# A change to a kernel

A Trainium2 kernel in raw Bass. Each change is traced through the code before it is run; then its result is given, and at the end why.

## The inputs

From the reference program:

~~~python
D_MODEL = 1024
BATCH = 1
SEQ = 256
DEPTH = 1
CHUNK = 64
D_POOL = D_MODEL // 2
POOL_WINDOWS = (2, 4, 8, 16)
POOL_GROUPS = len(POOL_WINDOWS)
POOL_GROUP_DIM = D_POOL // POOL_GROUPS
D_CONV = D_MODEL // 2
CONV_WIDTH = 3
D_IN = D_POOL + 3 * D_CONV + 2 * D_MODEL
N_KEYS = 128
N_EXPERTS = N_KEYS * N_KEYS
PEER_HEADS = 8
PEER_QUERY_DIM = 256
PEER_HALF = PEER_QUERY_DIM // 2
PEER_TOPK = 16
PEER_TOKEN_BLOCK = 128
RMS_EPS = 1e-6
HEAD_DIM = 64
MIX_WIDTH = D_MODEL
RWKV_WIDTH = MIX_WIDTH // 2
MOBA_WIDTH = MIX_WIDTH - RWKV_WIDTH
RWKV_HEADS = RWKV_WIDTH // HEAD_DIM
MOBA_HEADS = MOBA_WIDTH // HEAD_DIM
DECAY_LORA = max(32, int(round(1.8 * D_MODEL ** 0.5 / 32)) * 32)
AAA_LORA = max(32, int(round(1.8 * D_MODEL ** 0.5 / 32)) * 32)
GATE_LORA = max(32, int(round(0.6 * D_MODEL ** 0.8 / 32)) * 32)
RWKV_LN_EPS = 64e-5
RWKV_PROJ = 3 * RWKV_WIDTH + DECAY_LORA + AAA_LORA + GATE_LORA
MOBA_PROJ = 3 * MOBA_WIDTH
IN_COLS = RWKV_PROJ + MOBA_PROJ
TOP_K = 4
def setup_inputs(seed=0):
    out = dict(first_inputs(seed))
    for name, value in second_inputs(seed + 1).items():
        if name != "x":
            out[name + "_2"] = value
    return out
def setup_inputs(seed=0):
    import zlib
    import numpy as np
    out = dict(_drawn_inputs(seed))
    spreads = {}
    factors = {'pool_scale': 2.718,
     'norm1_g_2': 3.817,
     'rwkv_w_up_2': 8.0,
     'rwkv_k_k_2': 36.216,
     'rwkv_k_a_2': 3.604,
     'rwkv_ln_g_2': 38.848,
     'rwkv_ln_b_2': 64.0,
     'q_norm_g_2': 6.982,
     'k_norm_g_2': 7.706,
     'b_router_2': 45.304,
     'b_gate_up_2': 64.0,
     'b_down_2': 190.288,
     'norm2_g_2': 8.0}
    for name, (base, spread) in spreads.items():
        noise = np.random.default_rng([zlib.crc32(name.encode()), seed]).standard_normal(out[name].shape)
        drawn = base * np.exp(spread * noise) if base else spread * noise
        out[name] = __import__('jax').numpy.asarray(drawn.astype(out[name].dtype))
    for name, factor in factors.items():
        out[name] = (out[name] * factor).astype(out[name].dtype)
    return out
~~~

## The kernel

This version passes the check below. Parts that the changes do not touch are left out, as marked.

~~~python
from contextlib import ExitStack
import numpy as np
import concourse.bass as bass
from concourse import mybir
F32 = mybir.dt.float32
U32 = mybir.dt.uint32
I32 = mybir.dt.int32
ALU = mybir.AluOpType
ACT = mybir.ActivationFunctionType
AX_X = mybir.AxisListType.X
P = 128
D = 1024
T = 256
TT = T // P
KD = D // P
CW = 256
# ... lines 17 to 31 left out
NH = 8
HD = 64
CL = 32
NC = T // CL
LN_EPS = 64e-5
NE = 32
TOPE = 4
CAP = 64
# ... lines 40 to 45 left out
MBANK = ((4, 5), (6, 7))
V_BANK = (4, 5)
GRAM_BANK = (4, 0)
FG_BANK = (4, 5, 2, 3)
Y_BANK = (0, 1, 4, 5)
# ... lines 51 to 76 left out
    for tt in range(TT):
# ... lines 78 to 124 left out
def first_slots():
    at = {"sum": 0, "norm": 1, "gain": 2, "norm1": 3, "xn": 4, "xres": 5, "turn": 6, "msq": 20, "msum": 21, "rms": 22, "qk": 23, "mscore0": 24, "soft": 26,
          "exp": 27, "prob0": 28, "prob1": 28, "mturn0": 30, "mturn1": 31, "att": 33,
          "mixl": 23, "loin": 24, "lora": 26, "sigw": 27, "scan": 29, "mixk": 29, "ksum": 31, "kn": 31, "exps": 32, "mixr": 32,
          "kmod": 33, "rkk": 34, "bonus": 35, "gup": 36, "mixv": 36, "kk": 37, "tilde": 38, "bon": 39, "tok": 40,
          "gram0": 42, "gram1": 43, "nt": 44, "aff": 40, "z1": 64, "wu": 65, "phi0": 71, "phi1": 72, "q2": 78, "yp": 79,
          "ys": 82, "ln1": 88, "ln2": 90, "ln3": 91, "tn0": 99, "tn1": 100, "norm2": 100, "route": 104, "wr": 8, "more": 8}
# ... lines 132 to 146 left out
rw5.0 rw5.1 exps mixr kmod rw6.0 rw6.1 rkk rw7.0 bonus rw7.1 mixv gup kk mb0.0 mb0.1 tilde mb1.0 mb1.1 bon mb2.0 mb2.1 aff mb3.0 mb3.1 msq
mb4.0 mb4.1 msum rms mb5.0 qk mb5.1 tok mscore0 gram0 mscore1 gram1 nt soft pow1 exp pow2 prob0 prob1 mturn0 pow3 mturn1 pow4 att pow5
om0 z1 om1 wu fg0 fg1 fg2 fg3 phi0 om2 st0 phi1 st1 om3 st2 q2 yp st3 ys ln1 ln2 ln3 or0 or1 or2 or3 tn0 norm2 tn1 route""".split()
# ... lines 150 to 190 left out
def build(nc, xd, stream, colsd, matsd, rowsd, badad, expert_uv, w_gate_up, w_down, bias_moe, out):
    with ExitStack() as ctx:
        def sb(name, shape, dt=F32):
            return ctx.enter_context(nc.sbuf_tensor(name, shape, dt))
        def sem(name):
            return ctx.enter_context(nc.semaphore(name))
        ring = sb("ring", [P, SLOTS, CHUNK])
        xres = sb("xres", [P, TT, D])
        gates_mats = sb("gates_mats", [P, 2 * D + N_MATS])
        gates = gates_mats[:, 0:2 * D].rearrange("p (a d) -> p a d", a=2)
        mats = gates_mats[:, 2 * D:2 * D + N_MATS]
        cols = sb("cols", [P, N_COLS])
        modcols = sb("modcols", [P, 4, KD])
        evcols = sb("evcols", [P, 2, KD])
        ident = sb("ident", [P, P])
        ones = sb("ones", [P, P])
        headblk = sb("headblk", [P, P])
        mask_st = sb("mask_st", [P, 2, CL])
        mask_ts = sb("mask_ts", [P, CL])
        ident_c = sb("ident_c", [P, CL])
        ident2 = sb("ident2", [P, HD])
        late = sb("late", [P, 2 * P])
        before = late[:, 0:P]
        iota_slot = late[:, P:2 * P]
        peer_w = sb("peer_w", [P, 1, 4])
        iota16 = sb("iota16", [P, TOPK])
        iota_e = sb("iota_e", [P, NE + 1])
        bias_of = sb("bias_of", [P, CAP])
        brow_r = sb("brow_r", [P, NE])
        stat = sb("stat", [P, 16])
        picks = sb("picks", [P, TT, NE])
        AR = 24256
        arena = sb("arena", [P, AR])
        psum = ctx.enter_context(nc.psum_tensor("psum", [P, 8, 512], F32))
# ... lines 225 to 256 left out
        S = area(4096, TT, HP, NK)
# ... lines 258 to 267 left out
        sel_f = area(14400, 2, PAIR * TOPK)
        diag = area(19584, 4, 64)
        peer_i = area(19904, TT, HK).bitcast(U32)
        peer_h = late[:].rearrange("p (a k) -> p a k", a=TT)
        ada_sum = area(0, 2, 4, CW)
        brow = gates_mats[:, 512:2048].rearrange("p (i c) -> p i c", i=N_PARTS)
# ... lines 274 to 279 stand in the diff
        full_ts = peer_g[:, 0, :]
        def tiles(at0, at1, *dims):
            return [area(at0, *dims), area(at1, *dims)]
        xn3 = tiles(0, 17536, D)
        hT3 = tiles(3584, 18560, KD, P)
        mk = area(1024, 4, T)
# ... lines 286 to 291 left out
        sc = [area(7168, NH, P), area(17536, NH, T)]
# ... lines 293 to 303 left out
        gg = tiles(14208, 13312, 4, P)
        bon = tiles(14720, 13824, 4, P)
        bt = tiles(15232, 14336, 4, P)
        kt_ = tiles(15744, 14848, 4, P)
        ar = tiles(16256, 15360, 4, 2, P)
        restart = tiles(0, 11024, P)
        tok = tiles(3584, 3072, 4, W2)
        wu = tiles(5632, 5120, NH, P)
        gr = tiles(6656, 6144, 2, NH, 2 * CL)
        nts = tiles(7680, 7168, NH, CL)
        si = tiles(7936, 7424, NH, 2, CL)
        pw_t = tiles(8448, 7936, NH, CL)
        az = tiles(8704, 8192, NH, 2, HD)
        phi = tiles(11776, 11264, P // CL, 4, HD)
        qt = tiles(9728, 9216, 4, P)
        yT = tiles(15232, 14336, 4, P)
        dn = tiles(5632, 7168, 4, P)
        dsq = tiles(6144, 7680, 4, P)
        drs = tiles(6656, 8192, 4, P)
        ga_t = tiles(7680, 6656, 512)
        state_a = [mats[:, 256 * i:256 * i + 256].rearrange("p (a b) -> p a b", a=4) for i in range(2)]
        states = [area(256 * i, 4, HD) for i in range(3)] + [state_a[0], state_a[1], state_a[0], area(16896, 4, HD),
                                                            area(20096, 4, HD)]
# ... lines 327 to 353 left out
        shifted_col = peer_g[:, 0, 4 * NC:4 * NC + 15].unsqueeze(2)
# ... lines 355 to 362 left out
        vec_step = sem("vec_step")
# ... lines 364 to 425 left out
        tok_mm = sem("tok_mm")
        tok_ready = sem("tok_ready")
# ... lines 428 to 443 left out
        st_out = sem("st_out")
        ys_mm = sem("ys_mm")
        ys_out = sem("ys_out")
        ln_mm = sem("ln_mm")
        ln_sq = sem("ln_sq")
        ln_norm = sem("ln_norm")
        y_done = sem("y_done")
# ... lines 451 to 508 left out
        def last_pass_place(q):
            return ((NE - 1) * E_PAIRS + q) % PLACES
        def further_passes(eng, work):
            eng.wait_ge(count_ready, 1)
            count = eng.value_load(most_i[0:1, 0:1], min_val=0, max_val=T)
            with eng.If(count > CAP):
# ... lines 515 to 520 stand in the diff
            for tt in range(TT):
                sp.dma_start(xres[:, tt, :], xd[tt * P:(tt + 1) * P, :]).then_inc(loaded_x[tt], 16)
            sp.dma_start(cols[:], colsd).then_inc(loaded_c, 16)
            held = {}
            for n in LOADS:
                if C_MB + N_GATHER <= n < C_MB + N_GATHER + GR:
# ... lines 527 to 576 left out
        def _(pool):
# ... lines 578 to 597 left out
            make(pool.memset(stat[:, 6:7], EPS))
            make(pool.memset(stat[:, 7:8], LN_EPS))
            make(number(iota_e[:], [[1, NE + 1]]))
            make(number(bias_of[:], [[0, CAP]], by_row=1))
            hb = headblk[:].rearrange("p (b c) -> p b c", b=2)
            make(keep(hb, ones[:].rearrange("p (b c) -> p b c", b=2), [[-HD, 2], [0, HD]], ALU.is_ge, by_row=1))
            make(keep(hb, hb, [[HD, 2], [0, HD]], ALU.is_ge, base=HD - 1, by_row=-1))
# ... lines 605 to 633 left out
        def _(act):
            norms = [0]
            def deviation(tt, to=2):
                norms[0] += 1
                act.wait_ge(ms_ready, norms[0])
                act.activation(stat[:, to + tt:to + tt + 1], stat[:, tt:tt + 1], ACT.Sqrt).then_inc(std_ready, 1)
            def tile_turned(n, dst, tt, banks, scale=None, bias=None):
                for j in range(2):
                    act.wait_ge(turned[n], 2 * tt + j + 1)
                    ts = slice(tt * P, (tt + 1) * P)
                    src = psum[:, banks[j], :].rearrange("p (a t) -> p a t", a=4)
                    if scale is None:
                        act.copy(dst[:, 4 * j:4 * j + 4, ts], src).then_inc(hT_ready[n], 4)
                    else:
                        for i in range(4):
                            k = 4 * j + i
                            act.activation(dst[:, k, ts], src[:, i, :], ACT.Identity, scale=scale(k),
                                           bias=bias(k)).then_inc(hT_ready[n], 1)
# ... lines 652 to 655 left out
            for k in range(KD):
                act.wait_ge(turned[0], k // 2 + 1)
                act.activation(hT[:, k, :], psum[:, 4 + k // 2, k % 2 * T:k % 2 * T + T], ACT.Copy,
                               scale=col("g_mix", k)).then_inc(hT_ready[0], 1)
# ... lines 660 to 663 left out
            act.dma_start(brow_r[:], rowsd[:, 2 * D:2 * D + NE].to_broadcast([P, NE])).then_inc(loaded_p, 16)
            act.wait_ge(consts, 1)
            def modulation(i):
                act.wait_ge(mod_mm, i + 1)
                part = ADA_PARTS[i]
                if part in (2, 5):
                    for h in range(2):
                        if part == 2:
                            act.copy(gates[:, 0, 512 * h:512 * h + 512], psum[:, 2 + h, :]).then_inc(mod_out, 1)
                        else:
                            rows = slice(CAP * h, CAP * h + CAP)
# ... lines 675 to 679 left out
            for n in range(N_Z):
# ... lines 681 to 688 left out
                if n == 6:
                    act.wait_ge(p_ready, 1)
                    act.dma_start(gffn, rowsd[:, 0:D].to_broadcast([P, D])).then_inc(loaded_rows, 16)
                if 0 < ADA_AT.get(n, 0) < 5:
                    modulation(ADA_AT[n] - 1)
                if ADA_AT.get(n) == 4:
                    act.wait_ge(group_mm, 1)
                    for g in range(POOL_G):
                        act.activation(aT[:, g, :], psum[:, GROUP_BANK[g], (g % 2) * T:(g % 2) * T + T], ACT.Copy,
                                       scale=col("pool_scale", g)).then_inc(a_ready, 1)
# ... lines 699 to 718 left out
            def gate_exp(g):
                act.wait_ge(exp_in, g + 1)
                tt, h, n = GROUPS[g]
                at = slice(h * TOPK, (h + n) * TOPK)
                act.activation(peer_g[:, tt, at], peer_g[:, tt, at], ACT.Exp).then_inc(exp_out, 1)
            def weight(c):
# ... lines 725 to 731 left out
                act.activation(peer_w[:, 0, c % 4:c % 4 + 1], one, ACT.Copy,
                               scale=peer_g[:, tt, k:k + 1]).then_inc(weight_step, 1)
# ... lines 734 to 736 left out
                act.activation(diag[:, c % 4, :], ident2[:], ACT.Copy,
                               scale=peer_w[:, 0, c % 4:c % 4 + 1]).then_inc(diag_ready, 1)
            def attention(tt):
                a, b = tt * P, (tt + 1) * P
                nk = tt + 1
                B0, B1 = MBANK[tt]
                for q, dst in enumerate((mq[tt], mk[:, :, a:b], mv[:, tt, :].rearrange("p (a t) -> p a t", a=4))):
                    yield "mb%d.1" % (2 * q + 1)
                    act.wait_ge(chunk_done, AT["mb", MB_ORDER[2 * q + 1], tt] + 1)
# ... lines 746 to 751 stand in the diff
                act.activation(mrs[tt], mrs[tt], ACT.Exp, scale=-0.5).then_inc(m_norm, 1)
                yield "exp"
                act.wait_ge(mexp_in, tt + 1)
                for h in range(NH):
                    act.activation(sc[tt][:, h, :], sc[tt][:, h, :], ACT.Exp, scale=float(HD) ** -0.5,
                                   bias=mx[:, 0, h:h + 1], accum_out=mx[:, 1, h:h + 1]).then_inc(mexp_out, 1)
# ... lines 758 to 766 left out
            def mixer(tt):
# ... lines 768 to 773 left out
                for j in range(1 if tt else 2):
                    act.wait_ge(turned[2], 2 * tt + j + 1)
                    src = psum[:, j, :].rearrange("p (a t) -> p a t", a=4)
                    for i in range(4):
                        k = 4 * j + i
                        act.activation(hT3[tt][:, k, :], src[:, i, :], ACT.Identity, scale=evcols[:, 0, k:k + 1],
                                       bias=modcols[:, 0, k:k + 1]).then_inc(hT_ready[2], 1)
# ... lines 781 to 783 left out
                    src = psum[:, 2 + q % 2, :].rearrange("p (a t) -> p a t", a=4)
                    if q:
                        act.copy(pt[tt][:, 2 * i:2 * i + 4, 1:], src).then_inc(rw_out, 1)
                    else:
                        act.copy(pt[tt][0:LAST, 14, 1:], src[0:LAST, 2, :])
                        act.copy(pt[tt][:, 12:14, 1:], src[:, 0:2, :]).then_inc(rw_out, 1)
# ... lines 790 to 795 stand in the diff
                act.activation(ps[tt][0:LAST, 14, :], ps[tt][0:LAST, 14, :], ACT.Sigmoid).then_inc(lora_in, 1)
                yield "rw3.1"
                columns(1)
                yield "sigw"
                for i, dst, bias in ((0, wd[tt], "w0"), (1, aa[tt], "a0")):
                    act.wait_ge(lora_mm, 3 * tt + i + 1)
                    for c in range(4):
                        act.activation(dst[:, c, :], psum[:, i, c * P:(c + 1) * P], ACT.Sigmoid,
                                       bias=col(bias, c)).then_inc(sig_out, 1)
# ... lines 805 to 810 stand in the diff
                act.activation(t1[tt], t1[tt], ACT.Exp, scale=-0.5).then_inc(knorm_out, 1)
                c = float(np.exp(-0.5))
                act.wait_ge(log_ready, tt + 1)
                act.activation(bt[tt], pc[tt], ACT.Exp, scale=c).then_inc(dec_out, 1)
                act.wait_ge(dec_out, 3 * tt + 1)
                act.activation(pc[tt], pc[tt], ACT.Exp, scale=-c).then_inc(dec_out, 1)
                act.activation(wd[tt], wd[tt], ACT.Exp, scale=-c).then_inc(dec_out, 1)
# ... lines 818 to 821 left out
                act.copy(gg[tt], psum[:, 2, :].rearrange("p (a t) -> p a t", a=4)).then_inc(sig_out, 1)
                yield "tok"
                for i in range(0, 4, 2):
                    act.wait_ge(tok_mm, 4 * tt + i + 1)
                    dst = tok[tt][:, i, :].rearrange("p (h c) -> p h c", h=NH) if i else az[tt][:, :, 0, :]
                    act.copy(dst, psum[:, i, :].rearrange("p (h c) -> p h c", h=NH)).then_inc(tok_ready, 1)
                for lv in range(1, 5):
                    yield "pow%d" % lv
# ... lines 830 to 841 stand in the diff
                    if m:
                        yield "norm2"
                        deviation(tt)
                    yield "tn%d" % m
                    act.wait_ge(turned[3], 2 * tt + m + 1)
                    act.copy(hT4[:, 4 * m:4 * m + 4, :],
# ... lines 848 to 854 left out
            act.dma_start(gfin, rowsd[:, D:2 * D].to_broadcast([P, D])).then_inc(loaded_rows, 16)
# ... lines 856 to 875 left out
            act.wait_ge(ys_mm, 2 * TT)
            act.copy(gmoe, gmoe_first).then_inc(gmoe_moved, 1)
            act.wait_ge(exp_in, len(GROUPS) + 1)
            act.activation(eqe, eqe, ACT.Exp).then_inc(exp_out, 1)
# ... lines 880 to 882 left out
            def experts(p):
                front(p * (NE + 1))
                with act.Fori(0, NE) as e:
# ... lines 886 to 888 left out
                    act.activation(sg, ag, ACT.Sigmoid, scale=ALPHA).then_inc(sg_ready, 1)
# ... lines 890 to 897 left out
        def _(dve):
            steps = [0]
            def ordered(ins):
                steps[0] += 1
                ins.then_inc(vec_step, 1)
                dve.wait_ge(vec_step, steps[0])
            norms = [0]
            def norm(tt, dst, src):
                norms[0] += 1
                dve.tensor_tensor_reduce(dst, src, src, 1.0 / D, EPS, ALU.mult, ALU.add,
                                         stat[:, tt:tt + 1]).then_inc(ms_ready, 1)
                dve.wait_ge(std_ready, norms[0])
                ordered(dve.reciprocal(stat[:, 4 + tt:5 + tt], stat[:, 2 + tt:3 + tt]))
                dve.wait_ge(ms_ready, norms[0])
            def scaled(tt, dst, src):
                return dve.tensor_scalar(dst, src, stat[:, 4 + tt:5 + tt], None, ALU.mult)
# ... lines 914 to 918 left out
            for tt in range(TT):
                dve.wait_ge(loaded_x[tt], 16)
                dve.tensor_tensor_reduce(xn[:, tt, :], xres[:, tt, :], xres[:, tt, :], 1.0 / D, EPS, ALU.mult, ALU.add,
                                         stat[:, tt:tt + 1]).then_inc(ms_ready, 1)
            norms[0] += TT
            dve.wait_ge(ms_ready, TT)
            for tt in range(TT):
                dve.wait_ge(std_ready, tt + 1)
                ordered(dve.reciprocal(stat[:, 4 + tt:5 + tt], stat[:, 2 + tt:3 + tt]))
# ... lines 928 to 932 left out
            for g in range(POOL_G):
                dve.tensor_scalar(few[:, g, :], few[:, g, :], float(2 << g), None, ALU.min).then_inc(vec_step, 1)
            steps[0] += POOL_G
            dve.wait_ge(vec_step, steps[0])
            ordered(dve.reciprocal(few, few))
            dve.tensor_scalar(bias_of[NE:2 * NE], bias_of[NE:2 * NE], -float(NE), None, ALU.add).then_inc(vec_step, 1)
            steps[0] += 1
            ordered(dve.tensor_scalar(bias_of[2 * NE:3 * NE], bias_of[2 * NE:3 * NE], 1.0 - 2 * NE, None, ALU.add))
            dve.wait_ge(turned[0], KD // 2)
            def ada_part(i):
# ... lines 943 to 948 left out
                for k in range(KD):
                    for a, b in runs:
# ... lines 951 to 957 left out
                        if k < KD - 1:
                            ins.then_inc(vec_step, 1)
                            steps[0] += 1
                        else:
                            ins.then_inc(ada_summed, 1)
                    if k < KD - 1:
                        dve.wait_ge(vec_step, steps[0])
# ... lines 965 to 976 left out
            dve.tensor_tensor(pT[:, 0:4:2, :], q_a[:, 0:4:2, 16:], cnt[:, 0:4:2, :], ALU.mult).then_inc(vec_step, 1)
            steps[0] += 1
# ... lines 979 to 986 left out
            for t in range(4):
                dve.tensor_scalar(cT[:, t, :], cv[:, t, 0:T], col("conv_w", t), None, ALU.mult).then_inc(vec_step, 1)
            steps[0] += 4
            dve.wait_ge(vec_step, steps[0])
            for w in (1, 2):
                for t in range(4):
                    dve.scalar_tensor_tensor(cT[:, t, :], cv[:, t, w:w + T], col("conv_w", 4 * w + t), cT[:, t, :],
                                             ALU.mult, ALU.add).then_inc(vec_step, 1)
                steps[0] += 4
                dve.wait_ge(vec_step, steps[0])
# ... lines 997 to 1008 left out
            def gated(tt, ks):
                ts = slice(tt * P, (tt + 1) * P)
                for k in ks:
# ... lines 1012 to 1015 left out
                    dve.tensor_tensor(ga, ab[:, 0, :], ga, ALU.mult).then_inc(vec_step, 1)
                    steps[0] += 1
                    ordered(dve.tensor_tensor(gb, ab[:, 1, :], gb, ALU.mult))
                    dve.tensor_tensor(mT[:, k, ts], ga, gb, ALU.add).then_inc(m_ready, 1)
# ... lines 1020 to 1039 left out
            dve.tensor_tensor(ident2[:], ident[:, 0:HD], ident[:, HD:P], ALU.add).then_inc(gate_made, 1)
# ... lines 1041 to 1043 left out
            def step(n, op):
                for i in range(n):
                    op(i).then_inc(vec_step, 1)
                steps[0] += n
                dve.wait_ge(vec_step, steps[0])
# ... lines 1049 to 1138 left out
            def bank4(bank):
                return psum[:, bank, :].rearrange("p (a t) -> p a t", a=4)
            def attention(tt):
# ... lines 1142 to 1168 left out
                dve.tensor_scalar(mx[:, 0, :], mx[:, 0, :], -float(HD) ** -0.5, None, ALU.mult).then_inc(mexp_in, 1)
                for par in range(2):
                    yield "prob%d" % par
                    hs = slice(4 * par, 4 * par + 4)
                    dve.wait_ge(mexp_out, NH * tt + 4 * par + 4)
# ... lines 1174 to 1177 left out
            def mixer(tt):
# ... lines 1179 to 1190 left out
                dve.tensor_tensor(x[:, 0:512], x[:, 0:512], psum[:, 6 * tt, :], ALU.add).then_inc(vec_step, 1)
                for i in range(2):
                    rows, o = slice(64 * i, 64 * i + 64), 64 * (1 - i)
                    dve.tensor_tensor(x[rows, 512:], x[rows, 512:], psum[o:o + 64, 6 * tt + 1, :],
                                      ALU.add).then_inc(vec_step, 1)
                steps[0] += 3
                dve.wait_ge(vec_step, steps[0])
                yield "norm"
                def one(at):
                    return stat[:, at + tt:at + tt + 1]
# ... lines 1201 to 1211 left out
                dve.scalar_tensor_tensor(one(0), one(8), one(10), stat[:, 6:7], ALU.mult, ALU.add).then_inc(ms_ready, 1)
# ... lines 1213 to 1221 left out
                if tt:
                    dve.wait_ge(turned[2], 2 * tt + 2)
                    src = bank4(1)
# ... lines 1225 to 1243 left out
                differences(12, 14).then_inc(vec_step, 1)
                steps[0] += 1
# ... lines 1246 to 1255 left out
                for c in range(4):
                    dve.tensor_scalar(kk[tt][:, c, :], k[:, c, :], col("k_k", c), None, ALU.mult).then_inc(vec_step, 1)
                steps[0] += 4
                dve.wait_ge(vec_step, steps[0])
# ... lines 1260 to 1262 left out
                for c in range(4):
                    dve.tensor_tensor_scan(pc[tt][:, c, :], restart[tt], wd[tt][:, c, :], 0.0, ALU.mult,
                                           ALU.add).then_inc(vec_step, 1)
                steps[0] += 4
                dve.wait_ge(vec_step, steps[0])
# ... lines 1268 to 1270 left out
                dve.tensor_scalar(t1[tt], bank4(0), 1e-24, None, ALU.max).then_inc(kn_in, 1)
# ... lines 1272 to 1279 left out
                for c in range(4):
                    dve.tensor_scalar(t2[tt][:, c, :], aa[tt][:, c, :], -1.0, col("k_a", c), ALU.add,
                                      ALU.mult).then_inc(vec_step, 1)
                steps[0] += 4
                dve.wait_ge(vec_step, steps[0])
# ... lines 1285 to 1295 left out
                if tt == 0:
                    dve.tensor_copy(shifted_col[:, 0:14], p_[:, 0:14, P:PT1]).then_inc(vec_step, 1)
                    steps[0] += 1
# ... lines 1299 to 1306 left out
                dve.tensor_tensor(bt[tt], bt[tt], aa[tt], ALU.mult).then_inc(vec_step, 1)
                steps[0] += 1
                dve.wait_ge(dec_out, 3 * tt + 3)
                dve.tensor_copy(pl[:, :, 4 * tt:4 * tt + 4], pc[tt][:, :, CL - 1:P:CL]).then_inc(vec_step, 1)
                steps[0] += 1
                dve.scalar_tensor_tensor(ar[tt][:, :, 0, :], kk[tt], -1.0, wd[tt], ALU.mult, ALU.mult).then_inc(vec_step, 1)
                steps[0] += 1
                ordered(dve.tensor_tensor(ar[tt][:, :, 1, :], r, pc[tt], ALU.mult))
                yield "bon"
                dve.wait_ge(bon_mm, tt + 1)
                dve.tensor_tensor(bon[tt], bank4(1), v, ALU.mult).then_inc(tilde, 1)
# ... lines 1318 to 1322 left out
                for c in range(4):
                    dve.scalar_tensor_tensor(bon[tt][:, c, :], bon[tt][:, c, :], col("ln_b", c), gg[tt][:, c, :], ALU.add,
                                             ALU.mult).then_inc(vec_step, 1)
                steps[0] += 4
                dve.wait_ge(vec_step, steps[0])
                for c in range(4):
                    dve.tensor_scalar(gg[tt][:, c, :], gg[tt][:, c, :], col("ln_g", c), None,
# ... lines 1330 to 1338 stand in the diff
                    src = psum[:, GRAM_BANK[i]:GRAM_BANK[i] + 2, 0:2 * P].rearrange("p b (c x) -> p b c x", c=4)
                    mask = mask_st[:].rearrange("p a t -> p (a t)").unsqueeze(1).unsqueeze(1)
                    dve.tensor_tensor(gr[tt][:, i, :, :].rearrange("p (c b) x -> p b c x", b=2), src,
                                      mask.to_broadcast([P, 2, 4, 2 * CL]), ALU.mult).then_inc(gram_out, 1)
                yield "nt"
                dve.wait_ge(gram_out, 2 * tt + 1)
                sh = [P, NH, CL]
                dve.tensor_tensor(si[tt][:, :, 1, :], gr[tt][:, 0, :, 0:CL], ident_c[:].unsqueeze(1).to_broadcast(sh),
                                  ALU.add).then_inc(nt_out, 1)
                dve.wait_ge(nt_mm, tt + 1)
                dve.tensor_tensor(nts[tt].rearrange("p (c b) t -> p b c t", b=2),
                                  psum[:, 2:4, 0:P].rearrange("p b (c t) -> p b c t", c=4),
                                  mask_ts[:].unsqueeze(1).unsqueeze(1).to_broadcast([P, 2, 4, CL]),
                                  ALU.mult).then_inc(nt_out, 1)
                for lv in range(1, 6):
# ... lines 1354 to 1356 left out
                    out = psum[:, 0, 0:NH * w].rearrange("p (h t) -> p h t", h=NH)
# ... lines 1358 to 1364 left out
                dve.tensor_copy(az[tt][:, :, 1, :], psum[:, 0, :].rearrange("p (h c) -> p h c", h=NH)).then_inc(wu_out, 1)
                yield "wu"
                for q in range(2):
                    dve.wait_ge(wu_mm, 3 * tt + q + 2)
                    dve.tensor_copy(wu[tt][:, 4 * q:4 * q + 4, :], bank4(1 + q)).then_inc(wu_out, 1)
                for j, b0 in enumerate(FG_BANK[0::2]):
                    yield "phi%d" % j
                    dve.wait_ge(fg_mm, 4 * tt + 4)
                    f = psum[:, b0:b0 + 2, 0:T].rearrange("p b (c j) -> p b c j", c=4)
# ... lines 1374 to 1383 stand in the diff
                    if g < NC - 1:
                        dve.wait_ge(st_mm, g + 1)
                        dve.tensor_tensor(states[g + 1], psum[:, FG_BANK[c], T:2 * T].rearrange("p (a i) -> p a i", a=4),
                                          pl[:, :, g:g + 1].to_broadcast([P, 4, HD]), ALU.mult).then_inc(st_out, 1)
                    if c == 2:
# ... lines 1389 to 1414 stand in the diff
                    cs = slice(2 * m * CW, 2 * (m + 1) * CW)
                    ordered(dve.tensor_tensor(ga_t[tt], psum[:, OUT_BANK[tt] + m, :], gates[:, 0, cs], ALU.mult))
                    dve.tensor_tensor(xres[:, tt, cs], xres[:, tt, cs], ga_t[tt], ALU.add).then_inc(xn_ready[3], 1)
                    dve.wait_ge(xn_ready[3], 2 * tt + m + 1)
                yield "norm2"
# ... lines 1420 to 1424 left out
                ordered(dve.scalar_tensor_tensor(lg[:, tt, :], psum[:, 3, 0:NE], stat[:, 4 + tt:5 + tt], brow_r[:],
# ... lines 1426 to 1456 left out
            def router_weights():
                ordered(dve.tensor_reduce(most, psum[:, 6, TT * NE:TT * NE + NE], AX_X, ALU.max))
                dve.tensor_copy(most_i, most).then_inc(count_ready, 1)
                sh = [P, TT, NE]
                dve.tensor_tensor(eqe, lg, top8[:, :, 0:1].to_broadcast(sh), ALU.subtract).then_inc(exp_in, 1)
                dve.wait_ge(exp_out, len(GROUPS) + 1)
                ordered(dve.tensor_tensor(wts, eqe, picks[:], ALU.mult))
                ordered(dve.tensor_reduce(wsum[:, 0, :], wts, AX_X, ALU.add))
                ordered(dve.reciprocal(wsum[:, 1, :], wsum[:, 0, :]))
                ordered(dve.tensor_tensor(wts, wts, wsum[:, 1, :].unsqueeze(2).to_broadcast(sh), ALU.mult))
# ... lines 1467 to 1472 left out
            def front_out(f):
# ... lines 1474 to 1477 left out
                sc_ = evcols[:, 1, :].rearrange("p (h j) -> p j h", h=2).unsqueeze(3).to_broadcast(sh4)
                sf_ = modcols[:, 2, :].rearrange("p (h j) -> p j h", h=2).unsqueeze(3).to_broadcast(sh4)
# ... lines 1480 to 1524 left out
        def _(pe):
# ... lines 1526 to 1540 left out
            def idle_products(n, bank, blocks=4):
                for _ in range(n):
                    pe.matmul(psum[:, bank, 0:blocks * P].rearrange("p (a c) -> p a c", a=blocks), ident[:],
                              ones[:].unsqueeze(1).to_broadcast([P, blocks, P]), start=True, stop=True)
# ... lines 1545 to 1604 left out
            def branches(tt, ks):
                ts = slice(tt * P, (tt + 1) * P)
# ... lines 1607 to 1640 left out
            def query_block(u, i):
                m, tt = UNITS[u]
                n = C_Q + 2 * m + i // 2
                cs, ts = slice(i % 2 * P, (i % 2 + 1) * P), slice(tt * P, (tt + 1) * P)
# ... lines 1645 to 1704 left out
            def attention(tt):
                nkt = tt + 1
                B0, B1 = MBANK[tt]
                for p, i in enumerate(MB_ORDER):
                    n = AT["mb", i, tt]
                    half = psum[:, MBANK[tt][p // 2] if p < 4 else V_BANK[tt], (p % 2) * CW:(p % 2 + 1) * CW]
# ... lines 1711 to 1718 left out
                    for c in range(2):
                        if c:
                            yield "mb%d.1" % p
                        if i >= 4:
                            for k in range(4 * c, 4 * c + 4):
                                last = pe.matmul(half, hT3[tt][:, k, :], wide(n)[:, k, :], start=(k == 0), stop=(k == KD - 1),
                                                 skip_group_check=True)
# ... lines 1726 to 1770 left out
            def mixer(tt):
# ... lines 1772 to 1782 left out
                for p, i in enumerate(RW_ORDER):
                    n = AT["rw", i, tt]
                    half = psum[:, 2 + p // 2 % 2, (p % 2) * CW:(p % 2 + 1) * CW]
# ... lines 1786 to 1816 left out
                    if p == 5:
# ... lines 1818 to 1820 left out
                        pe.matmul(psum[:, 0, :], headblk[:], t1[tt].rearrange("p a t -> p (a t)"), start=True,
# ... lines 1822 to 1825 left out
                pe.matmul(psum[:, 1, :], headblk[:], t2[tt].rearrange("p a t -> p (a t)"), start=True,
# ... lines 1827 to 1836 left out
                yield "tok"
                pe.wait_ge(tilde, tt + 1)
                pe.wait_ge(sig_out, 9 * tt + 9)
                for i, src in enumerate((ar[tt][:, :, 0, :], bt[tt], kt_[tt], ps[tt][:, 8:12, :])):
                    for c in range(4):
                        last = pe.transpose(psum[:, i, c * P:(c + 1) * P], src[:, c, :], ident[:])
                    last.then_inc(tok_mm, 1)
                def chunk_rows(ch):
                    return slice(CL * ch, CL * ch + CL)
                for i, src in enumerate((bt[tt], kt_[tt])):
# ... lines 1847 to 1851 left out
                    if i:
                        pe.wait_ge(tok_ready, 4 * tt + 4)
                    for c in range(4):
                        for ch in range(P // CL):
                            ts = chunk_rows(ch)
                            for par in range(2):
                                rows = slice(HD * par, HD * par + HD)
                                at = 2 * CL * c
                                last = pe.matmul(psum[ts, GRAM_BANK[i] + par, at:at + 2 * CL], src[rows, c, ts], ar[tt][rows, c, :, ts],
# ... lines 1861 to 1863 left out
                for c in range(4):
                    for ch in range(P // CL):
                        ts = chunk_rows(ch)
                        for par in range(2):
                            rows = slice(HD * par, HD * par + HD)
                            last = pe.matmul(psum[ts, 2 + par, c * CL:(c + 1) * CL], ar[tt][rows, c, 0, ts], bt[tt][rows, c, ts],
                                             start=True, stop=True)
                last.then_inc(nt_mm, 1)
                def within(bank, lhs, rhs, w):
                    for h in range(NH):
                        b, at = bank + h * w // W2, h * w % W2
                        for ch in range(P // CL):
                            ts = chunk_rows(ch)
                            last = pe.matmul(psum[ts, b, at:at + w], lhs[ts, h, :], rhs(ts, h), start=True, stop=True)
                    return last
                power, inverse, both = (lambda ts, h: si[tt][ts, h, 0, :], lambda ts, h: si[tt][ts, h, 1, :],
                                        lambda ts, h: si[tt][ts, h, :, :])
                begun = lambda ts, h: gr[tt][ts, 0, h, 0:CL]
                for lv in range(1, 6):
# ... lines 1883 to 1891 left out
                    if lv < 5:
                        within(2, s_src, lambda ts, h: t_src[ts, h, :], CL).then_inc(pt_mm, 1)
# ... lines 1894 to 1897 left out
                def heads_of(t):
                    return t.rearrange("p (h c) -> p h c", h=NH)
                v_tok = heads_of(tok[tt][:, 3, :])
                yield "z1"
                pe.wait_ge(ix_out, 4 * tt + 4)
                within(0, gr[tt][:, 1, :, 0:CL], lambda ts, h: v_tok[ts, h, :], HD).then_inc(wu_mm, 1)
                yield "wu"
                pe.wait_ge(wu_out, 3 * tt + 1)
                for h in range(NH):
                    for ch in range(P // CL):
                        ts = chunk_rows(ch)
                        last = pe.matmul(psum[ts, 1 + h // 4, h % 4 * P:h % 4 * P + P], si[tt][ts, h, 1, :],
                                         az[tt][ts, h, :, :], start=True, stop=True)
                    if h % 4 == 3:
                        last.then_inc(wu_mm, 1)
                for c in range(4):
                    yield "fg%d" % c
                    pe.wait_ge(wu_out, 3 * tt + 3)
                    for i in range(3):
                        for ch in range(P // CL):
                            rows = slice(CL * ch, CL * ch + CL)
                            for par in range(2):
                                h = 2 * c + par
                                hs = slice(h * HD, (h + 1) * HD)
                                x, y = ((wu[tt][rows, h, 0:HD], tok[tt][rows, 1, hs]),
                                        (tok[tt][rows, 1, hs], wu[tt][rows, h, HD:P]),
                                        (tok[tt][rows, 2, hs], tok[tt][rows, 3, hs]))[i]
                                at = (T if i else 0) + c * HD
                                last = pe.matmul(psum[HD * par:HD * par + HD, FG_BANK[ch], at:at + HD], x, y, start=(c == 0 and i == 0),
                                                 stop=False, skip_group_check=True)
                                if c == 3 and i == 2 and par:
                                    last.then_inc(fg_mm, 1)
                def by_chunk(off, lhs, rhs, first):
                    for c in range(4):
                        for ch in range(P // CL):
                            ts = chunk_rows(ch)
                            for par in range(2):
                                last = pe.matmul(psum[HD * par:HD * par + HD, Y_BANK[ch], off + c * CL:off + (c + 1) * CL],
                                                 lhs[ts, 2 * c + par, :], rhs[ts, 2 * c + par, :],
                                                 start=first(c), stop=False, skip_group_check=True)
                    return last
                for ch in range(P // CL):
                    yield "st%d" % ch
                    g = tt * (P // CL) + ch
                    if g < NC - 1:
                        pe.wait_ge(fg_out, 2 * tt + ch // 2 + 1)
                        if g:
                            pe.wait_ge(st_out, g)
                        for c in range(4):
                            for par in range(2):
                                rows = slice(HD * par, HD * par + HD)
                                at = T + c * HD
                                last = pe.matmul(psum[rows, FG_BANK[ch], at:at + HD], phi[tt][rows, ch, c, :],
                                                 states[g][rows, c, :], start=False, stop=True, skip_group_check=True)
                        last.then_inc(st_mm, 1)
                    if ch == 2:
                        yield "q2"
                        by_chunk(0, wu[tt][:, :, 0:HD], gr[tt][:, 0, :, CL:], lambda c: c == 0)
                        yield "yp"
                        by_chunk(P, v_tok, gr[tt][:, 1, :, CL:], lambda c: False)
                        by_chunk(P, wu[tt][:, :, HD:P], gr[tt][:, 0, :, CL:], lambda c: False).then_inc(yp_mm, 1)
                yield "ys"
                pe.wait_ge(q2_out, 2 * tt + 2)
                for ch in range(P // CL):
                    if tt * (P // CL) + ch:
                        pe.wait_ge(st_out, tt * (P // CL) + ch)
                    ts = chunk_rows(ch)
                    for c in range(4):
                        for par in range(2):
                            rows = slice(HD * par, HD * par + HD)
                            last = pe.matmul(psum[rows, Y_BANK[ch], P + c * CL:P + (c + 1) * CL],
                                             states[tt * (P // CL) + ch][rows, c, :], qt[tt][rows, c, ts],
# ... lines 1970 to 1990 stand in the diff
                    last.then_inc(chunk_done, 1)
                for m in range(2):
                    yield "tn%d" % m
                    if tt and m:
                        idle_products(1, 2, 2)
# ... lines 1996 to 2000 left out
                if tt:
# ... lines 2002 to 2005 left out
                    pe.matmul(psum[:, 6, NE:3 * NE].rearrange("p (a e) -> p a e", a=2), ones[:],
                              picks[:, 0:1, :].to_broadcast([P, 2, NE]), start=True, stop=False, skip_group_check=True)
# ... lines 2008 to 2016 left out
            def output(tt):
                for n in range(N_O2):
                    yield "om%d" % n
                    chunk(AT["o2", n, tt])
                    if n == 0:
# ... lines 2022 to 2027 stand in the diff
                                  skip_group_check=True)
            first = [started(attention(0)), started(mixer(0)), started(output(0))]
            for c in range(PICKS):
                weighted(c)
                if c in BLOCK_OF:
# ... lines 2033 to 2043 left out
            idle_products(1, 7)
            pe.wait_ge(picks_ready, TT)
            pe.matmul(psum[:, 6, NE:2 * NE], before, picks[:, 1, :], start=False, stop=True, skip_group_check=True)
            pe.matmul(psum[:, 6, 2 * NE:3 * NE], ones[:], picks[:, 1, :], start=False, stop=True,
                      skip_group_check=True).then_inc(router_mm, 1)
# ... lines 2049 to 2058 left out
            def biases(f):
                pe.wait_ge(sel_ready, f + 1)
                for i, h in ((0, 0), (1, 1), (2, 0), (0, 1), (1, 0), (2, 1)):
                    rows, half = slice(NE * i, NE * i + NE), slice(CAP * h, CAP * h + CAP)
                    pe.matmul(psum[half, (0, 1, 5)[i], :], sel_e[rows], bmoe[rows, h * 512:h * 512 + 512],
                              start=True, stop=False, skip_group_check=True)
# ... lines 2065 to 2070 left out
            def expert(it, f, pair):
                pe.wait_ge(xT_ready, f + 1)
                for kt in range(GU_CHUNKS):
# ... lines 2074 to 2077 left out
                    for gu in range(2):
                        for h in range(2):
                            at = gu * FF + h * 512
                            last = pe.matmul(psum[CAP * h:CAP * h + CAP, gu, :], x, w[:, at:at + 512],
                                             start=False, stop=(kt == GU_CHUNKS - 1), skip_group_check=True)
# ... lines 2083 to 2100 left out
                for q in range(DN_CHUNKS):
# ... lines 2102 to 2104 left out
                    for i in range(2):
                        kt = 2 * q + i
                        a_in = act_t[:, kt % 4, CAP * (kt // 4):CAP * (kt // 4) + CAP]
                        for h in range(2):
                            last = pe.matmul(psum[CAP * h:CAP * h + CAP, 5, :], a_in,
                                             w[:, i * D + h * 512:i * D + h * 512 + 512],
                                             start=False, stop=(kt == KD - 1), skip_group_check=True)
# ... lines 2112 to 2117 left out
                for tt in range(TT):
                    for h in range(2):
                        rows = slice(CAP * h, CAP * h + CAP)
# ... lines 2121 to 2139 left out
            def front(p):
# ... lines 2141 to 2143 left out
                idle_products(1, 7, 2)
                front_turn(f0)
                idle_products(1, 7)
# ... lines 2147 to 2218 left out
~~~

## The check

Each version is built for the chip and then run in the instruction-level simulator with its race detector on. The run must end, and the outputs must be finite and agree with the reference within bounds. A version can fail by a data race, a semaphore race, a deadlock, NaN or inf, wrong values, a read of memory that it has not written, or a refusal by the build. The simulator fills memory that was never written with NaN and refuses most reads of bytes that still belong to an earlier tile.

## Change 1, to the kernel above

~~~diff
--- before.py
+++ after.py
@@ -274,6 +274,7 @@
         rows_of = [area(20160 + CHUNK * i, 2, D) for i in range(OWN)]
         rows_of += [ring[:, i, :].rearrange("p (u d) -> p u d", u=2) for i in G_SLOTS]
         stat_c = sb("stat_c", [P, KD])
+        v_mean = sb("v_mean", [P, NH])
         gsm = sb("gsm", [P, 4, HEADS])
         peer_g = sb("peer_g", [P, TT, HK])
         full_st = area(19656, 2, P)
@@ -515,6 +516,10 @@
                 with eng.Fori(1, PASSES) as p:
                     with eng.If(count > p * CAP):
                         work(p)
+        def token_half(t, j):
+            return t[:, :, HD * j:HD * j + HD].rearrange("p c (s t) -> p s c t", s=2)
+        def y_half(j, at):
+            return psum[:, Y_BANK[2 * j]:Y_BANK[2 * j] + 2, at:at + P].rearrange("p s (c t) -> p s c t", c=4)
         block = ctx.enter_context(nc.Block())
         @block.sync
         def _(sp):
@@ -746,6 +751,7 @@
                     bank = MBANK[tt][q] if q < 2 else V_BANK[tt]
                     act.copy(dst, psum[:, bank, :].rearrange("p (a t) -> p a t", a=4)).then_inc(mb_out, 1)
                 yield "rms"
+                act.preload_act_table_set("natural_log_exp_and_others")
                 act.wait_ge(msum_mm, tt + 1)
                 act.activation(mrs[tt], psum[:, B0:B0 + 2, :], ACT.Ln, scale=1.0 / HD, bias=stat[:, 6:7]).then_inc(m_norm, 1)
                 act.wait_ge(m_norm, 2 * tt + 1)
@@ -790,6 +796,7 @@
                 yield "rw1.1"
                 columns(0)
                 yield "loin"
+                act.preload_act_table_set("sigmoid_and_others")
                 act.wait_ge(ps_ready, tt + 1)
                 act.activation(ps[tt][0:64, 12, :], ps[tt][0:64, 12, :], ACT.Tanh).then_inc(lora_in, 1)
                 act.activation(ps[tt][:, 13, :], ps[tt][:, 13, :], ACT.Sigmoid).then_inc(lora_in, 1)
@@ -805,6 +812,7 @@
                 yield "rw5.1"
                 columns(2)
                 yield "exps"
+                act.preload_act_table_set("natural_log_exp_and_others")
                 act.wait_ge(kn_in, tt + 1)
                 act.activation(t1[tt], t1[tt], ACT.Ln).then_inc(knorm_out, 1)
                 act.wait_ge(knorm_out, 2 * tt + 1)
@@ -830,12 +838,19 @@
                     dst = (nts, pw_t)[lv % 2][tt]
                     act.wait_ge(pt_mm, 4 * tt + lv)
                     act.copy(dst, psum[:, 2, 0:T].rearrange("p (h t) -> p h t", h=NH)).then_inc(pt_out, 1)
+                yield "ys"
+                for j in range(2):
+                    act.wait_ge(ys_mm, 2 * tt + j + 1)
+                    act.activation(token_half(dsq[tt], j), y_half(j, P), ACT.Square).then_inc(ln_sq, 1)
                 yield "ln2"
-                act.wait_ge(ln_mm, 2 * tt + 2)
-                act.activation(drs[tt], psum[:, 2, :].rearrange("p (a t) -> p a t", a=4), ACT.Ln, scale=1.0 / HD,
-                               bias=stat[:, 7:8]).then_inc(ln_norm, 1)
-                act.wait_ge(ln_norm, 2 * tt + 1)
-                act.activation(drs[tt], drs[tt], ACT.Exp, scale=-0.5).then_inc(ln_norm, 1)
+                act.preload_act_table_set("natural_log_exp_and_others")
+                for j in range(2):
+                    rs = drs[tt][:, :, HD * j:HD * j + HD]
+                    act.wait_ge(ln_mm, 2 * tt + j + 1)
+                    act.activation(rs, psum[:, 2, :].rearrange("p (a t) -> p a t", a=4)[:, :, HD * j:HD * j + HD], ACT.Ln,
+                                   scale=1.0 / HD, bias=stat[:, 7:8]).then_inc(ln_norm, 1)
+                    act.wait_ge(ln_norm, 4 * tt + 2 * j + 1)
+                    act.activation(rs, rs, ACT.Exp, scale=-0.5).then_inc(ln_norm, 1)
                 if tt:
                     act.dma_start(bmoe[0:3 * NE], bias_moe).then_inc(loaded_b, 16)
                 for m in range(2):
@@ -1330,9 +1345,14 @@
                                       ALU.mult).then_inc(vec_step, 1)
                 steps[0] += 4
                 yield "tok"
-                for i in (1, 3):
-                    dve.wait_ge(tok_mm, 4 * tt + i + 1)
-                    dve.tensor_copy(tok[tt][:, i, :], psum[:, i, :]).then_inc(tok_ready, 1)
+                dve.wait_ge(tok_mm, 4 * tt + 2)
+                dve.tensor_copy(tok[tt][:, 1, :], psum[:, 1, :]).then_inc(tok_ready, 1)
+                dve.wait_ge(tok_mm, 4 * tt + 4)
+                v_in = psum[:, 3, :].rearrange("p (h c) -> p h c", h=NH)
+                ordered(dve.tensor_reduce(v_mean[:], v_in, AX_X, ALU.add))
+                dve.scalar_tensor_tensor(tok[tt][:, 3, :].rearrange("p (h c) -> p h c", h=NH),
+                                         v_mean[:].unsqueeze(2).to_broadcast([P, NH, HD]), -1.0 / HD, v_in,
+                                         ALU.mult, ALU.add).then_inc(tok_ready, 1)
                 for i in range(2):
                     yield "gram%d" % i
                     dve.wait_ge(gram_mm, 2 * tt + i + 1)
@@ -1374,10 +1394,6 @@
                     dve.tensor_tensor(phi[tt][:, 2 * j:2 * j + 2, :, :], f,
                                       ident2[:].unsqueeze(1).unsqueeze(1).to_broadcast([P, 2, 4, HD]),
                                       ALU.add).then_inc(fg_out, 1)
-                def half(t, j):
-                    return t[:, :, HD * j:HD * j + HD].rearrange("p c (s t) -> p s c t", s=2)
-                def y_half(j, at):
-                    return psum[:, Y_BANK[2 * j]:Y_BANK[2 * j] + 2, at:at + P].rearrange("p s (c t) -> p s c t", c=4)
                 for c in range(P // CL):
                     yield "st%d" % c
                     g = tt * (P // CL) + c
@@ -1389,26 +1405,19 @@
                         yield "yp"
                         dve.wait_ge(yp_mm, tt + 1)
                         for j in range(2):
-                            dve.tensor_tensor(half(qt[tt], j), y_half(j, 0), half(ar[tt][:, :, 1, :], j),
+                            dve.tensor_tensor(token_half(qt[tt], j), y_half(j, 0), token_half(ar[tt][:, :, 1, :], j),
                                               ALU.add).then_inc(q2_out, 1)
                 yield "ys"
                 for j in range(2):
                     dve.wait_ge(ys_mm, 2 * tt + j + 1)
-                    dve.tensor_copy(half(yT[tt], j), y_half(j, P)).then_inc(ys_out, 1)
-                yield "ln1"
-                dve.wait_ge(ys_out, 2 * tt + 2)
-                dve.wait_ge(ln_mm, 2 * tt + 1)
-                ordered(dve.scalar_tensor_tensor(dn[tt], bank4(0), -1.0 / HD, yT[tt], ALU.mult, ALU.add))
-                dve.tensor_tensor(dsq[tt], dn[tt], dn[tt], ALU.mult).then_inc(ln_sq, 1)
-                dve.wait_ge(vec_step, steps[0])
-                dve.tensor_tensor(dn[tt], dn[tt], gg[tt], ALU.mult).then_inc(vec_step, 1)
-                steps[0] += 1
+                    dve.tensor_tensor(token_half(dn[tt], j), y_half(j, P), token_half(gg[tt], j), ALU.mult).then_inc(ys_out, 1)
                 yield "ln3"
-                dve.wait_ge(ln_norm, 2 * tt + 2)
-                dve.wait_ge(vec_step, steps[0])
-                dve.wait_ge(ln_sq, tt + 1)
-                ordered(dve.tensor_tensor(dn[tt], dn[tt], drs[tt], ALU.mult))
-                dve.tensor_tensor(yT[tt], dn[tt], bon[tt], ALU.add).then_inc(y_done, 1)
+                for j in range(2):
+                    ts = slice(HD * j, HD * j + HD)
+                    dve.wait_ge(ys_out, 2 * tt + j + 1)
+                    dve.wait_ge(ln_norm, 4 * tt + 2 * j + 2)
+                    ordered(dve.tensor_tensor(dn[tt][:, :, ts], dn[tt][:, :, ts], drs[tt][:, :, ts], ALU.mult))
+                    dve.tensor_tensor(yT[tt][:, :, ts], dn[tt][:, :, ts], bon[tt][:, :, ts], ALU.add).then_inc(y_done, 1)
                 for m in range(N_O2 // 2):
                     yield "or%d" % (2 * m + 1)
                     dve.wait_ge(chunk_done, AT["o2", 2 * m + 1, tt] + 1)
@@ -1970,21 +1979,17 @@
                                              start=False, stop=True, skip_group_check=True)
                     if ch % 2:
                         last.then_inc(ys_mm, 1)
-                yield "ln1"
-                pe.wait_ge(ys_out, 2 * tt + 2)
-                pe.matmul(psum[:, 0, :], headblk[:], yT[tt].rearrange("p a t -> p (a t)"), start=True,
-                          stop=True).then_inc(ln_mm, 1)
                 yield "ln2"
-                if tt:
-                    idle_products(1, 1, 2)
-                pe.wait_ge(ln_sq, tt + 1)
-                pe.matmul(psum[:, 2, :], headblk[:], dsq[tt].rearrange("p a t -> p (a t)"), start=True,
-                          stop=True).then_inc(ln_mm, 1)
+                for j in range(2):
+                    ts = slice(HD * j, HD * j + HD)
+                    pe.wait_ge(ln_sq, 2 * tt + j + 1)
+                    pe.matmul(psum[:, 2, :].rearrange("p (a t) -> p a t", a=4)[:, :, ts], headblk[:], dsq[tt][:, :, ts],
+                              start=True, stop=True, skip_group_check=True).then_inc(ln_mm, 1)
                 for n in range(N_O2):
                     yield "or%d" % n
                     if tt and n == 0:
                         idle_products(3, 1)
-                    pe.wait_ge(y_done, tt + 1)
+                    pe.wait_ge(y_done, 2 * tt + 2)
                     for k in range(4):
                         last = pe.matmul(psum[:, OUT_BANK[tt] + n // 2, (n % 2) * CW:(n % 2 + 1) * CW], yT[tt][:, k, :],
                                          wide(AT["o2", n, tt])[:, k, :], start=False, stop=(k == 3), skip_group_check=True)
@@ -2022,6 +2027,7 @@
                         pe.wait_ge(ym_ready, tt + 1)
                         if tt == 0:
                             pe.wait_ge(ys_out, 2)
+                            pe.wait_ge(ln_sq, 2)
                     for k in range(4):
                         pe.matmul(psum[:, OUT_BANK[tt] + n // 2, (n % 2) * CW:(n % 2 + 1) * CW], ymT[tt][:, k, :],
                                   wide(AT["o2", n, tt])[:, 4 + k, :], start=(n % 2 == 0 and k == 0), stop=False,
~~~

### Trace

1. Hunks in order:
- New `v_mean` [P, NH], fp32.
- `token_half` and `y_half` move to the outer scope.
- ACT gains table preloads at "rms", "loin", "exps" and "ln2".
- ACT gains a "ys" stage: Square of `y_half(j, P)` into `dsq`, two `ln_sq` increments per tile. "ln2" becomes two halves reading bank 2, with four `ln_norm` increments per tile.
- DVE "tok": V is centred from bank 3 through `v_mean`.
- DVE "ys" multiplies `y_half` by `gg` into `dn`. "ln1" is removed. "ln3" goes by halves, with `y_done` twice per tile.
- PE "ln1" is removed along with its `ys_out` wait. "ln2" is two matmuls into halves of bank 2. `y_done` is awaited at 2*tt+2. "om0" of tile 0 also waits for `ln_sq` 2.

2. Arithmetic. Does dropping the mean matmul lose the mean? `tok[tt][:, 3, :]` becomes v - sum/HD per head. It feeds z1, the third product of fg, and yp. The recurrence is linear in the value index, so a state and output built from centred V have zero mean over a head. `bon` multiplies the untransposed `v` and stays uncentred. The squares then give the variance, and (y*gg)*rs + bon equals the old form. This rests on a first state with zero mean, whose initialisation is not printed; nothing printed contradicts it.

3. `v_mean` operands. `tensor_reduce` reads bank 3 as [P, 8, 64] over X and writes [P, 8]. `ordered(...)` waits for it before the scalar_tensor_tensor reads it. That instruction has one PSUM input and one SBUF input, so the rule of one PSUM tensor input on VectorE holds. For the next tile's overwrite, PE's second gram waits for `tok_ready` 4*tt+4 and DVE waits for `gram_mm` 2*tt+2, so the earlier read has completed.

4. Is `gg` complete before "ys" reads it? Its four scalings add 4 to `vec_step`. The `ordered` reduce in "tok" waits on the total, which includes them. Closed.

5. SBUF overlap. `dsq[0]` is 6144..6656, inside `wu[0]` at 5632..6656. The last readers of `wu[0]` are the q2 and yp products, which precede the ys products on PE; MATMULs complete in program order, so `ys_mm` covers them. `dsq[1]` is 7680..8192 over `si[1]` and `pw_t[1]`, whose PE readers are also earlier. `drs[0]` at 6656..7168 lies in `gr[0]`, last read in yp. For tile 1, `gr[1]` at 6144..7168 lies over `dsq[0]` and `drs[0]`. DVE passed `ln_norm` 4 in "ln3", which implies both ln matmuls, and its own reads of `drs` are in `ordered(...)`, which waits for them. Closed.

6. Semaphore counts, tile 0: `ln_sq` 1, 2; `ln_mm` 1, 2; `ln_norm` 1 (Ln), 2 (Exp), 3, 4. ACT waits for 4*0+2*j+1 = 1, 3 and DVE for 2, 4. `y_done` reaches 2 and PE waits for 2. Tile 1: `ln_sq` 3, 4; `ln_norm` waits 5, 7 on ACT and 6, 8 on DVE; `y_done` 4. Every count agrees. `ln_sq` and `ys_out` depend only on `ys_mm`, so no new cycle appears.

7. ACT and DVE in "ys". After `ys_mm` 1, ACT runs `act.activation(token_half(dsq[tt], j), y_half(j, P), ACT.Square)` and DVE runs `dve.tensor_tensor(token_half(dn[tt], j), y_half(j, P), ...)`. Both read banks 0 and 1, columns 128..255, on all partitions. Does anything order them? Each waits only for `ys_mm`. The Trainium skill's PSUM page says that reads by two engines of one bank and quadrant at once collide too. The chip hazard is real, though a checker that looks only for pairs with a write may ignore it.

8. "ln2" on bank 2, tile 0. ACT issues both squares before it begins "ln2", so `ln_sq` reaches 2 without either `Ln`. PE does:
- `pe.wait_ge(ln_sq, 1)`, matmul into bank 2, tokens 0..63 of each a, `ln_mm` = 1.
- `pe.wait_ge(ln_sq, 2)`, matmul into bank 2, tokens 64..127 of each a, `ln_mm` = 2.

ACT does `act.wait_ge(ln_mm, 1)` and then Ln from bank 2, tokens 0..63. Does PE's second write wait for that read? PE has no wait on `ln_norm`. Does ACT wait for the second matmul before its first read? It waits for `ln_mm` 1 only; 2 is awaited at j = 1. The TensorE write of half 1 and the ScalarE read of half 0 are therefore unordered, in one bank across all four quadrants. Bytes are disjoint, but the same PSUM page says disjoint columns still collide. This is a bank conflict with a write in it. The old code had one matmul into bank 2 and ACT waited for it.

9. Does the second `start=True` spoil half 0's values? It clears written bits, not data, and half 0 is not accumulated further. Values stand; the ordering is the fault.

10. Removed `pe.wait_ge(ys_out, 2 * tt + 2)`. Which PE writes relied on it? For tile 0, om0 keeps `ys_out` 2 and adds `ln_sq` 2. For tile 1, "or0" begins with `idle_products(3, 1)`, writing all of bank 1 before the `y_done` wait. Bank 1 is `Y_BANK[1]`, read by DVE in "ys" at j = 0. PE's printed waits on this path are `ln_sq` 3 and 4, which ACT signals from its own reads. Nothing there includes DVE's `ys_out` 3. The om stages of tile 1 skip the `ys_out` wait. So the PE write of bank 1 and DVE's read of columns 128..255 overlap in bytes with no ordering. The smaller filler in "ln2" was removed; this one remains.

11. Table preloads. The sets named hold the functions used next: exp and ln together, sigmoid with tanh. Placement on ACT alters no data. Whether `Square` is in the active set is left to the load placement. `v_mean` adds 32 bytes per partition, too small to pursue.

12. Weighing. Algebra, counts and SBUF reuse hold. The first fault met with a write in it is step 8 in tile 0: PE's second ln2 matmul against ACT's first Ln in bank 2. Next is step 10 in tile 1, an outright unordered write against a read of the same bytes. Step 7 is an additional read pair. The forecast is a data race, with bank conflict included.

Verdict before the run: it fails with a data race (chance of passing: 9 in 100).

### Result

The version failed with a data race.

~~~text
PsumBankConflict: PSUM bank conflict (core 0): DVE READ(psum) and the earlier Activation READ(psum) both use PSUM bank 0, partitions 0-31, and nothing orders them: the earlier instruction is Activation instruction #774 and engine DVE is only synchronized with Activation instructions through #770.
Prior Instruction I-3447 : ACT Activation wait:S[ys_mm]>=1 out=[dt.float32@arena_set+6144:[[24256, 128], [32, 2], [128, 4], [1, 32]]] in=[dt.float32@psum_set+128:[[4096, 128], [512, 2], [1, 128]], 0, 1, 0] func=ActivationFunctionType.Square  update:S[ln_sq]++1
Current Instruction I-5559 : DVE TensorTensor wait:S[ys_mm]>=1 out=[dt.float32@arena_set+5632:[[24256, 128], [32, 2], [128, 4], [1, 32]]] in=[dt.float32@psum_set+128:[[4096, 128], [512, 2], [1, 128]], dt.float32@arena_set+14208:[[24256, 128], [32, 2], [128, 4], [1, 32]]] op=AluOpType.mult  update:S[ys_out]++1
~~~

## Trying a fix

Step 7 found this: I-3447 (ACT Square) and I-5559 (DVE mult) both read bank 0, each waiting only for `ys_mm` 1. DVE must wait for `ln_sq`. Steps 8 and 10 need cures too: Ln waits for both matmuls, and the bank 1 filler for `ys_out`.

~~~diff
--- before.py
+++ after.py
@@ -847,5 +847,5 @@
                 for j in range(2):
                     rs = drs[tt][:, :, HD * j:HD * j + HD]
-                    act.wait_ge(ln_mm, 2 * tt + j + 1)
+                    act.wait_ge(ln_mm, 2 * tt + 2)
                     act.activation(rs, psum[:, 2, :].rearrange("p (a t) -> p a t", a=4)[:, :, HD * j:HD * j + HD], ACT.Ln,
                                    scale=1.0 / HD, bias=stat[:, 7:8]).then_inc(ln_norm, 1)
@@ -1411,4 +1411,5 @@
                 for j in range(2):
                     dve.wait_ge(ys_mm, 2 * tt + j + 1)
+                    dve.wait_ge(ln_sq, 2 * tt + j + 1)
                     dve.tensor_tensor(token_half(dn[tt], j), y_half(j, P), token_half(gg[tt], j), ALU.mult).then_inc(ys_out, 1)
                 yield "ln3"
@@ -1989,4 +1990,5 @@
                     yield "or%d" % n
                     if tt and n == 0:
+                        pe.wait_ge(ys_out, 2 * tt + 2)
                         idle_products(3, 1)
                     pe.wait_ge(y_done, 2 * tt + 2)
~~~

Each DVE product now follows the square of the same banks, both bank 2 matmuls precede the first Ln, and the bank 1 filler follows DVE's reads. No increment is added, so every count stands. ACT's squares wait only for `ys_mm`, so no cycle appears. The risk left is a bank reuse by a left-out line, or the active table set for `Square`; both look smaller than the faults closed. Chance of passing: 82 in 100.

The patched version passed the check.

The run confirms the three waits together, though not on a chip; none of the three hunks was tested alone. "DVE must wait for `ln_sq`" overstates: ACT could wait for `ys_out` before each Square instead. The patch cures the fault and keeps the halves, but gives up the overlap of the two readers within one pair of banks and of the first Ln with the second matmul, which the bank rule did not allow. For the filler in bank 1, `ys_out` 2 * tt + 1 would do.

## Why change 1 failed

The deciding rule stands on the Trainium skill's PSUM page: two engines may not use one bank and quadrant at once, reads against reads included. Before the change only DVE read these columns, with `tensor_copy`, and the squares came later from `dn` in SBUF. A chip would be harmed if the reads overlap: the page measured ScalarE-read with VectorE-read as a `PSUM_COLLISION`, with colliding readers mostly getting wrong data.

The trace in hindsight. The verdict was right, but it rested first on another pair. Step 7 holds the reported pair.

Step 7 calls the chip hazard real, which holds; its guess in "may ignore it" does not fit this checker, which stopped on two reads. Step 12 ranks the faults wrongly for the outcome in "Step 7 is an additional read pair", after placing step 8 first. In this run the step 7 pair was met first; its Square produces the `ln_sq` that step 8's matmul awaits, and its product on DVE waits only for `ys_mm` 1.

Steps 8 and 10 describe further races by the code; no run reports them. The patched version orders both: ACT waits for `ln_mm` 2 * tt + 2 before its first Ln, and PE waits for `ys_out` 2 * tt + 2, which is 4 in tile 1, before the filler into bank 1.

Step 2 rested on an unprinted initial state.

To carry over. When a change makes a second engine read a PSUM result that one engine read before, look for an order between the two readers, by one wait or a chain of waits, for each bank and quadrant that both use; a shared wait on the producer does not order them, and read against read counts as a conflict, also at disjoint columns.
